# A change to a kernel

A Trainium2 kernel in Tile for eight cores. Each change is traced through the code before it is run; then its result is given, and at the end why.

## The inputs

From the reference program:

~~~python
D_MODEL = 1024
BATCH = 1
SEQ = 1024
DEPTH = 1
N_ATTN_HEADS = 8
HEAD_DIM = 64
ATTN_WIDTH = N_ATTN_HEADS * HEAD_DIM
N_CONV_GROUPS = 8
CONV_GROUP_DIM = 64
CONV_WIDTH = N_CONV_GROUPS * CONV_GROUP_DIM
CONV_KSIZE = 3
D_FF = 2816
Q_BLOCK = 128
N_SUBLAYERS = 3
N_MOD = 3
EPS = 1e-6
FFN_RES_WEIGHT = 0.5
MIX_IN_WIDTH = 3 * CONV_WIDTH + 3 * ATTN_WIDTH + 2 * D_MODEL
kernel_name = "hybrid_shortconv_stickbreaking_macaron_block"
_drawn_inputs = setup_float32
def setup_float32(seed: int = 0) -> dict:
    key = jax.random.key(0)
    ks = jax.random.split(key, 24)
    f32 = jnp.float32
    L, D = DEPTH, D_MODEL
    def nrm(k, shape, s):
        return jax.random.normal(k, shape, f32) * s
    return {
        "x": nrm(ks[0], (BATCH, SEQ, D), 1.0),
        "c": nrm(ks[1], (BATCH, D), 1.0),
        "w_ada": nrm(ks[2], (L, D, N_SUBLAYERS * N_MOD * D), 0.5 * D ** -0.5),
        "b_ada": nrm(ks[3], (L, N_SUBLAYERS * N_MOD * D), 0.02),
        "norm1_g": 1.0 + nrm(ks[4], (L, D), 0.02),
        "ffn1_w_gu": nrm(ks[5], (L, D, 2 * D_FF), D ** -0.5),
        "ffn1_w_down": nrm(ks[6], (L, D_FF, D), D_FF ** -0.5),
        "norm2_g": 1.0 + nrm(ks[7], (L, D), 0.02),
        "w_mix_in": nrm(ks[8], (L, D, MIX_IN_WIDTH), D ** -0.5),
        "b_merge": nrm(ks[9], (L, 2, D), 0.02),
        "conv_w": nrm(ks[10], (L, CONV_KSIZE, CONV_WIDTH), CONV_KSIZE ** -0.5),
        "w_conv_out": nrm(ks[11], (L, CONV_WIDTH, D), CONV_WIDTH ** -0.5),
        "w_attn_out": nrm(ks[12], (L, ATTN_WIDTH, D), ATTN_WIDTH ** -0.5),
        "w_out": nrm(ks[13], (L, D, D), D ** -0.5),
        "norm3_g": 1.0 + nrm(ks[14], (L, D), 0.02),
        "ffn2_w_gu": nrm(ks[15], (L, D, 2 * D_FF), D ** -0.5),
        "ffn2_w_down": nrm(ks[16], (L, D_FF, D), D_FF ** -0.5),
        "final_g": 1.0 + nrm(ks[17], (D,), 0.02),
    }
def setup_float32(seed=0):
    import zlib
    import numpy as np
    out = dict(_drawn_inputs(seed))
    spreads = {}
    factors = {'norm1_g': 8.0,
     'norm2_g': 7.217,
     'b_merge': 8.0,
     'norm3_g': 64.0,
     'final_g': 8.093,
     'w_attn_out': 3.04}
    for name, (base, spread) in spreads.items():
        noise = np.random.default_rng([zlib.crc32(name.encode()), seed]).standard_normal(out[name].shape)
        drawn = base * np.exp(spread * noise) if base else spread * noise
        out[name] = __import__('jax').numpy.asarray(drawn.astype(out[name].dtype))
    for name, factor in factors.items():
        out[name] = (out[name] * factor).astype(out[name].dtype)
    return out
def setup_inputs():
    return {k: jnp.asarray(v).astype(jnp.bfloat16) for k, v in setup_float32(0).items()}
~~~

## The kernel

This version passes the check below.

~~~python
import contextlib
import itertools
import concourse.bass as bass
import concourse.tile as tile
from concourse import mybir
BF = mybir.dt.bfloat16
F32 = mybir.dt.float32
ALU = mybir.AluOpType
AF = mybir.ActivationFunctionType
AX = mybir.AxisListType
GROUPS = [list(range(8))]
ALL = ("core_a", "core_b", "hbm")
P = 128
H = 64
EPS = 1e-6
HS = 2816 // 8
HT = ((0, 128), (128, 128), (256, 96))
NEG = -1.0e30
def input_shard_spec():
    return {
        "x": (None, ALL, None),
        "c": (None, ALL),
        "w_ada": (None, ALL, None),
        "ffn1_w_down": (None, ALL, None),
        "ffn2_w_down": (None, ALL, None),
    }
def kernel(tc, ins, outs):
    nc = tc.nc
    pid = nc.sync.partition_id()
    pidv = nc.vector.partition_id()
    pidg = nc.gpsimd.partition_id()
    paced = []
    def load(out, in_, depth=0, eng=None, after=None):
        i = (eng or nc.sync).dma_start(out=out, in_=in_)
        prev = [after] if after is not None else []
        if depth:
            if len(paced) >= depth:
                prev.append(paced[-depth])
            paced.append(i)
        for p in prev:
            tc.add_manual_dep(i.ins, p.ins.name,
                              mybir.DependencyInfo(mybir.DependencyClass.Sync, mybir.DependencyReason.DATA),
                              reason="pace weight loads")
        return i
    with (
        tc.sbuf_pool(name="wp", bufs=1) as wp,
        tc.sbuf_pool(name="ap", bufs=1) as ap,
        tc.sbuf_pool(name="sp", bufs=3) as sp,
        tc.psum_pool(name="pb", bufs=4) as pb,
        tc.psum_pool(name="pa", bufs=2) as pa,
        tc.manual_schedule(engines={mybir.EngineType.PE, mybir.EngineType.Activation, mybir.EngineType.DVE,
                                    mybir.EngineType.SP}),
    ):
        sent_by = {}
        order = []
        @contextlib.contextmanager
        def exchange(name, dst, sems, hold=None):
            if hold is not None:
                tc.hold_ready_signals(GROUPS, sent_by[hold].ins, stream=name)
            with tc.collective(replica_groups=GROUPS, shared_outs=[d[:] for d in dst], sems=sems, stream=name) as cc:
                with tc.issue_after(sent_by[order[-1]].ins) if order else contextlib.nullcontext():
                    yield cc
            sent_by[name] = cc.last_trigger
            order.append(name)
        def b1(name, shape=None, dt=F32):
            return pb.tile(shape or [P, 512], dt, name=name, tag="b1")
        def b2(name):
            return pa.tile([P, 1024], F32, name=name, tag="b2")
        xr = ap.tile([P, 1024], BF, name="xr", tag="t0")
        for c in range(2):
            load(xr[:, c * 512:(c + 1) * 512], ins["x"][0, :, c * 512:(c + 1) * 512])
        craw = ap.tile([P, 1], BF, name="craw")
        load(craw[:], ins["c"][0, :].rearrange("(p o) -> p o", o=1))
        wada = wp.tile([P, 9216], BF, name="wada", tag="Wg")
        load(wada[:, 0:2048], ins["w_ada"][0, :, 0:2048])
        vec = ap.tile([P, P], BF, name="vec")
        load(vec[0:72, :], ins["b_ada"][0, :].rearrange("(j p) -> j p", p=P))
        for i, nm in enumerate(("norm1_g", "norm2_g", "norm3_g")):
            load(vec[72 + 8 * i:80 + 8 * i, :], ins[nm][0, :].rearrange("(j p) -> j p", p=P))
        load(vec[96:112, :], ins["b_merge"][0, :, :].rearrange("t (j p) -> (t j) p", p=P), eng=nc.gpsimd)
        load(vec[112:124, :], ins["conv_w"][0, :, :].rearrange("t (j p) -> (t j) p", p=P), eng=nc.gpsimd)
        fgr = ap.tile([8, P], BF, name="fgr")
        load(fgr[:], ins["final_g"][:].rearrange("(j p) -> j p", p=P), eng=nc.gpsimd)
        def load_gu(nm, tag, depth=0):
            w = wp.tile([P, 8, 2, HS], BF, name=nm + "_s", tag=tag)
            src = ins[nm][0, :, :].rearrange("(k p) (g n) -> p k g n", p=P, g=2)
            for k in range(8):
                load(w[:, k, :, :], src[:, k, :, bass.ds(pid * HS, HS)], depth)
            return w
        def load_dn(nm, tag, depth=0):
            w = wp.tile([P, 3, 1024], BF, name=nm + "_s", tag=tag)
            src = ins[nm][0, :, :]
            for t in range(2):
                load(w[:, t, :], src[t * P:(t + 1) * P, :], depth)
            load(w[0:96, 2, :], src[256:352, :], depth)
            return w
        D = 3
        wgu1 = load_gu("ffn1_w_gu", "wgu1")
        wd1 = load_dn("ffn1_w_down", "wd1", D)
        for i in range(2048, 9216, 1024):
            load(wada[:, i:i + 1024], ins["w_ada"][0, :, i:i + 1024], D)
        ident = ap.tile([P, P], BF, name="ident")
        nc.gpsimd.memset(ident[:], 0.0)
        nc.gpsimd.affine_select(out=ident[:], in_=ident[:], pattern=[[-1, P]], compare_op=ALU.not_equal,
                                fill=1.0, base=0, channel_multiplier=1)
        nhalf = ap.tile([P, 1], F32, name="nhalf")
        nc.vector.memset(nhalf[:], -0.5)
        epst = ap.tile([P, 1], F32, name="epst")
        nc.vector.memset(epst[:], EPS)
        ones = ap.tile([P, P], BF, name="ones")
        nc.vector.memset(ones[:], 1.0)
        neg1 = ap.tile([P, P], BF, name="neg1")
        nc.vector.memset(neg1[:], -1.0)
        zer = ap.tile([P, P], BF, name="zer")
        nc.vector.memset(zer[:], 0.0)
        hsel = ap.tile([P, 2], F32, name="hsel")
        nc.vector.memset(hsel[:], 0.0)
        nc.vector.memset(hsel[0:64, 0:1], 1.0)
        nc.vector.memset(hsel[64:128, 1:2], 1.0)
        hmask = ap.tile([P, 1], F32, name="hmask")
        nc.vector.tensor_copy(hmask[:], hsel[:, bass.ds(pidv % 2, 1)])
        halo = ap.tile([P, 9, 8], F32, name="halo")
        nc.vector.memset(halo[:, 0, :], 0.0)
        tri = ap.tile([P, P], BF, name="tri")
        nc.gpsimd.affine_select(out=tri[:], in_=neg1[:], pattern=[[-1, P]], compare_op=ALU.is_gt,
                                fill=0.0, base=0, channel_multiplier=1)
        maskn = ap.tile([P, P], BF, name="maskn")
        nc.gpsimd.affine_select(out=maskn[:], in_=zer[:], pattern=[[1, P]], compare_op=ALU.is_gt,
                                fill=NEG, base=0, channel_multiplier=-1)
        scr = ap.tile([P, 1], F32, name="scr")
        def warm(n, bank=b1):
            ps = bank("warm")
            for i in range(n):
                nc.tensor.matmul(ps[:, 0:512].rearrange("p (a b) -> p a b", a=4), lhsT=zer[:],
                                 rhs=zer[:].unsqueeze(1).broadcast_to([P, 4, P]), start=True, stop=True)
        vecT = ap.tile([P, 124], F32, name="vecT")
        mod = ap.tile([P, 72], F32, name="mod")
        def ada_mm(lo, hi, tag):
            ps = b1("psada" + tag)
            for j in range(lo, hi):
                nc.tensor.matmul(ps[:, 2 * (j - lo):2 * (j - lo) + 2], lhsT=wada[:, j * P:(j + 1) * P], rhs=chl[:],
                                 start=True, stop=True)
            return lo, hi, tag, ps
        def ada_send(lo, hi, tag, ps, hold=None):
            n = hi - lo
            mine = ap.tile([P, n], F32, name="mine" + tag)
            mr = nc.vector.tensor_reduce(mine[:], ps[:, 0:2 * n].rearrange("p (n t) -> p n t", t=2), AX.X, ALU.add)
            every = ap.tile([P, 8, n], F32, name="every" + tag)
            with exchange("ada" + tag, [every], 1, hold) as cc:
                recv = cc.sems[0]
                inc = cc.remote_dma_broadcast_einops(every[:], mine[:], remote_sem=recv, repeat="R p f -> S p R f")
                cc.wait_inc(recv, inc, acquire=[every[:]])
            return lo, hi, every, mr
        def ada_sum(lo, hi, every, sent):
            red = ap.tile([P, hi - lo], F32, name="red%d" % lo)
            nc.vector.tensor_reduce(red[:], every[:].rearrange("p r f -> p f r"), AX.X, ALU.add)
            nc.vector.tensor_tensor(mod[:, lo:hi], red[:], vecT[:, lo:hi], ALU.add)
        def gscale(i):
            gs = ap.tile([P, 8], F32, name="gs%d" % i)
            nc.vector.scalar_tensor_tensor(gs[:], in0=mod[:, 24 * i + 8:24 * i + 16], scalar=1.0,
                                           in1=vecT[:, 72 + 8 * i:80 + 8 * i], op0=ALU.add, op1=ALU.mult)
            return gs
        def gate_half(i):
            gh = ap.tile([P, 8], F32, name="gh%d" % i)
            nc.vector.tensor_scalar(gh[:], mod[:, 24 * i + 16:24 * i + 24], 0.5, None, ALU.mult)
            return gh
        nc.scalar.activation(scr[:], epst[:], AF.Silu)
        junk = sp.tile([P, 1024], BF, name="junk", tag="w2", bufs=2)
        ssq = ap.tile([P, 2], F32, name="ssq")
        nc.scalar.activation(junk[:, 512:1024], xr[:, 512:1024], AF.Square, accum_out=ssq[:, 1:2])
        nc.vector.tensor_tensor_reduce(junk[:, 0:512], xr[:, 0:512], xr[:, 0:512], 1.0, 0.0, ALU.mult, ALU.add, ssq[:, 0:1])
        ms = ap.tile([P, 1], F32, name="ms")
        nc.vector.tensor_tensor(ms[:], ssq[:, 0:1], ssq[:, 1:2], ALU.add)
        nc.vector.tensor_scalar(ms[:], ms[:], 1.0 / 1024, EPS, ALU.mult, ALU.add)
        inv1 = ap.tile([P, 1], F32, name="inv1")
        nc.gpsimd.tensor_tensor(inv1[:], ms[:], nhalf[:], ALU.pow)
        warm(9)
        cact = ap.tile([P, 1], F32, name="cact")
        nc.scalar.activation(cact[:], craw[:], AF.Silu)
        chl = ap.tile([P, 2], BF, name="chl")
        nc.vector.tensor_copy(chl[:, 0:1], cact[:])
        nc.vector.tensor_tensor(chl[:, 1:2], cact[:], chl[:, 0:1], ALU.subtract)
        ada_a = ada_mm(0, 16, "a")
        psv = b1("psv", [P, P], BF)
        nc.tensor.transpose(psv[:, 0:124], vec[0:124, :], ident[0:124, 0:124])
        xn = ap.tile([P, 1024], BF, name="xn", tag="t1")
        nc.vector.tensor_scalar(xn[:], xr[:], inv1[:, 0:1], None, ALU.mult)
        ada_a = ada_send(*ada_a)
        nc.vector.tensor_copy(vecT[:], psv[:, 0:124])
        xnT = ap.tile([P, 8, P], BF, name="xnT", tag="t2")
        xnf = xnT[:].rearrange("p a b -> p (a b)")
        for c in range(2):
            pst = b1("pst", [P, 512], BF)
            for d in range(4):
                nc.tensor.transpose(pst[:, d * P:(d + 1) * P], xn[:, (4 * c + d) * P:(4 * c + d + 1) * P], ident[:])
            (nc.vector.tensor_copy, nc.scalar.copy)[c](xnf[:, c * 512:(c + 1) * 512], pst[:])
        xT = ap.tile([P, 8, P], BF, name="xT")
        pst2 = b1("pst2", [P, 1024], BF)
        for d in range(8):
            nc.tensor.transpose(pst2[:, d * P:(d + 1) * P], xr[:, d * P:(d + 1) * P], ident[:])
        nc.scalar.copy(xT[:].rearrange("p a b -> p (a b)"), pst2[:])
        psf = b1("psf", [P, 8], BF)
        nc.tensor.transpose(psf[:], fgr[:], ident[0:8, 0:8])
        ada_sum(*ada_a)
        gs1 = gscale(0)
        fgT = ap.tile([P, 8], F32, name="fgT")
        nc.vector.tensor_copy(fgT[:], psf[:])
        warm(4)
        def gather(src, dst, n, chunks, name, hold=None):
            m = 8 // chunks
            with exchange(name, [dst[:, n, :, :, :]], chunks, hold) as cc:
                incs = []
                for i in range(chunks):
                    s = slice(i * m, (i + 1) * m)
                    incs.append(cc.remote_dma_broadcast_einops(
                        dst[:, n, s, :, :], src[:, s, n * H:(n + 1) * H], remote_sem=cc.sems[i],
                        repeat="R p k f -> S p k R f"))
                for i in range(chunks):
                    cc.wait_inc(cc.sems[i], incs[i], acquire=[dst[:, n, i * m:(i + 1) * m, :, :]])
        xna = ap.tile([P, 2, 8, 8, H], BF, name="xna", tag="A2")
        gather(xnT, xna, 0, 4, "xg0")
        scp = ap.tile([P, 1], F32, name="scp")
        with tc.issue_after(sent_by["xg0"].ins):
            nc.gpsimd.tensor_copy(scp[:], hsel[:, bass.ds(pidg % 2, 1)])
        def mod1(n, k):
            v = xna[:, n, k, :, :].rearrange("p r f -> p (r f)")
            nc.vector.tensor_scalar(v, v, gs1[:, k:k + 1], mod[:, k:k + 1], ALU.mult, ALU.add)
        def table(func, after):
            nc.scalar.activation(scr[0:after.shape[0], :], after, func, scale=0.0, bias=epst[0:after.shape[0], :])
        def rows(n):
            return slice(n * H, (n + 1) * H)
        def cols(v, m, f):
            return v.unsqueeze(2).broadcast_to([P, m, f])
        def gate_up(u, wgu, hT, n, t, hooks={}, split=1, bias=None):
            h0, hn = HT[t]
            pg, pu = b1("pg"), b1("pu")
            for g, ps in ((0, pg), (1, pu)):
                for k in range(8):
                    nc.tensor.matmul(ps[0:hn, :], lhsT=wgu[:, k, g, h0:h0 + hn],
                                     rhs=u[:, n, k, :, :].rearrange("p r f -> p (r f)"), start=k == 0, stop=k == 7)
                    if (g, k) in hooks:
                        hooks[g, k]()
            silu_mul(hT, n, t, pg, pu, bias, split)
        def silu_mul(hT, n, t, pg, pu, bias=None, split=1, inv=None):
            hn = HT[t][1]
            sg = sp.tile([P, 1024], F32, name="sg", tag="spf", bufs=2)
            f = H // split
            if inv is not None:
                nc.vector.tensor_tensor(sg[0:hn, 0:512], pg[0:hn, :], inv[0:hn, :], ALU.mult)
                nc.vector.tensor_tensor(sg[0:hn, 512:1024], pu[0:hn, :], inv[0:hn, :], ALU.mult)
                pg, pu = sg[:, 0:512], sg[:, 512:1024]
            for q in range(split):
                def part(v):
                    return v.rearrange("p (r f) -> p r f", f=H)[:, :, q * f:(q + 1) * f]
                o, g, u, s = part(hT[0:hn, t, n, :]), part(pg[0:hn, :]), part(pu[0:hn, :]), part(sg[0:hn, 0:512])
                if bias is None:
                    nc.scalar.activation(s, g, AF.Silu)
                    nc.vector.tensor_tensor(o, u, s, ALU.mult)
                else:
                    nc.scalar.activation(s, g, AF.Silu, bias=bias[0:hn, 2 * t:2 * t + 1])
                    nc.vector.scalar_tensor_tensor(o, in0=u, scalar=bias[0:hn, 2 * t + 1:2 * t + 2], in1=s,
                                                   op0=ALU.add, op1=ALU.mult)
        def gate_up_first(u, wgu, hT, ready=None, hook=None, bias=None, inv=None):
            ps = [[b1("pg"), b1("pu")] for t in range(2)]
            for k in range(8):
                if ready is not None:
                    ready(k)
                for t in range(2):
                    for g in range(2):
                        nc.tensor.matmul(ps[t][g][:], lhsT=wgu[:, k, g, t * P:(t + 1) * P],
                                         rhs=u[:, 0, k, :, :].rearrange("p r f -> p (r f)"), start=k == 0, stop=k == 7)
                if hook is not None:
                    hook(k)
            for t in range(2):
                silu_mul(hT, 0, t, *ps[t], bias=bias, inv=inv)
            pgu = b2("pgu")
            for g in range(2):
                for k in range(8):
                    nc.tensor.matmul(pgu[0:96, g * 512:(g + 1) * 512], lhsT=wgu[:, k, g, 256:352],
                                     rhs=u[:, 0, k, :, :].rearrange("p r f -> p (r f)"), start=k == 0, stop=k == 7)
            silu_mul(hT, 0, 2, pgu[:, 0:512], pgu[:, 512:1024], bias=bias, inv=inv)
        def down(hT, wd, rv, n, name, hold, hooks={}, f=H):
            copies = []
            with exchange(name, [rv], 48 if name == "d10" else 8, hold) as cc:
                incs = []
                pds = {}
                def mm(d, ts):
                    if d not in pds:
                        pds[d] = b1("pd", [P, 8, f])
                    for t in ts:
                        hn = HT[t][1]
                        nc.tensor.matmul(pds[d][:], lhsT=wd[0:hn, t, d * P:(d + 1) * P], rhs=hT[0:hn, t, n, :].rearrange("p (r f) -> p r f", f=H)[:, :, 0:f],
                                         start=t == 0, stop=t == 2)
                for d in range(4):
                    mm(d, (0, 1))
                for d in range(8):
                    mm(d, (2,) if d < 4 else (0, 1, 2))
                    pd = pds[d]
                    part = sp.tile([P, 8, f], BF, name="part", tag="part", bufs=8)
                    copies.append(nc.scalar.copy(part[:], pd[:]))
                    incs.append(cc.remote_dma_broadcast_einops(
                        rv[:, d, :, :], part[:], remote_sem=cc.sems[d], rearrange="R p S f -> S p R f"))
                    if d in hooks:
                        hooks[d]()
                for d in range(8):
                    cc.wait_inc(cc.sems[d], incs[d], acquire=[rv[:, d, :, :]])
            return copies
        def residual(rs, rv, h, hprev, gh, sq, ds):
            f = rs.stop - rs.start
            def add(d, ysum):
                nc.vector.scalar_tensor_tensor(h[:, d, rs], in0=ysum[:], scalar=gh[:, d:d + 1],
                                               in1=hprev[:, d, rs], op0=ALU.mult, op1=ALU.add)
                if d % 2 and sq is not None:
                    nc.scalar.activation(sq[:, d - 1:d + 1, 0:f], h[:, d - 1:d + 1, rs], AF.Square)
            last = None
            for d in ds:
                ysum = sp.tile([P, f], F32, name="ysum", tag="ysum", bufs=3)
                nc.vector.tensor_reduce(ysum[:], rv[:, d, :, :].rearrange("p r f -> p f r"), AX.X, ALU.add)
                if last is not None:
                    add(*last)
                last = (d, ysum)
            add(*last)
        def residual_pe(n, recv, h, hprev, gh, sq, d0):
            ys = b1("ys", [P, 2, H])
            for d in range(2):
                for i in range(8):
                    nc.tensor.matmul(ys[:, d, :], lhsT=ident[:], rhs=recv[:, n, d0 + d, i, :], start=i == 0, stop=i == 7)
            def rest():
                for d in range(2):
                    nc.vector.scalar_tensor_tensor(h[:, d0 + d, rows(n)], in0=ys[:, d, :], scalar=gh[:, d0 + d:d0 + d + 1],
                                                   in1=hprev[:, d0 + d, rows(n)], op0=ALU.mult, op1=ALU.add)
                nc.scalar.activation(sq[:, d0:d0 + 2, :], h[:, d0:d0 + 2, rows(n)], AF.Square)
            return rest
        def new_sq():
            return sp.tile([P, 8, H], BF, name="sq", tag="sq", bufs=2)
        def scaled(h, gs, rs):
            f = rs.stop - rs.start
            t = sp.tile([P, 8, f], F32, name="hn", tag="w2", bufs=2)
            nc.vector.tensor_tensor(t[:], h[:, :, rs], cols(gs[:], 8, f), ALU.mult)
            return t
        def inverse_rms(sq, inv, rs, after=None):
            f = rs.stop - rs.start
            pss = b2("pss")
            for d in range(8):
                nc.tensor.matmul(pss[:, 0:f], lhsT=ones[:], rhs=sq[:, d, :], start=d == 0, stop=d == 7)
            rt = sp.tile([P, H], F32, name="rt", tag="rt", bufs=2)
            nc.scalar.activation(rt[:, 0:f], pss[:, 0:f], AF.Sqrt, scale=1.0 / 1024, bias=epst[:])
            if after is not None:
                table(after, rt[:, 0:1])
            nc.vector.reciprocal(inv[:, rs], rt[:, 0:f])
        def modulated(n, t, inv, i, u, m=4):
            for c in range(0, 8, m):
                uc = u[:, c:c + m, rows(n)]
                w = uc
                if i is not None:
                    w = sp.tile([P, m, H], F32, name="mw", tag="ccs", bufs=2)[:]
                nc.vector.tensor_tensor(w, t[:, c:c + m, :], inv[:, rows(n)].unsqueeze(1).broadcast_to([P, m, H]), ALU.mult)
                if i is not None:
                    nc.vector.tensor_tensor(uc, w, cols(mod[:, 24 * i + c:24 * i + c + m], m, H), ALU.add)
        h1 = ap.tile([P, 8, P], F32, name="h1", tag="hA")
        u2 = ap.tile([P, 8, P], BF, name="u2", tag="umod")
        inv2 = ap.tile([P, P], F32, name="inv2")
        hT1 = ap.tile([P, 3, 2, 512], BF, name="hT1", tag="hT")
        recv1 = ap.tile([P, 2, 8, 8, H], BF, name="recv1", tag="A4")
        gate_up_first(xna, wgu1, hT1, ready=lambda k: mod1(0, k))
        ada_b = ada_send(*ada_mm(16, 72, "b"), hold="xg0")
        sent = ada_b[3]
        gather(xnT, xna, 1, 4, "xg1", "xg0")
        down(hT1, wd1, recv1[:, 0, :, :, :], 0, "d10", "xg0")
        ada_sum(*ada_b)
        gh1, gh2, gh3 = gate_half(0), gate_half(1), gate_half(2)
        gs2, gs3 = gscale(1), gscale(2)
        shl = ap.tile([P, 8, 2], BF, name="shl")
        nc.vector.tensor_copy(shl[:, :, 0], mod[:, 48:56])
        nc.vector.tensor_tensor(shl[:, :, 1], mod[:, 48:56], shl[:, :, 0], ALU.subtract)
        for k in range(8):
            mod1(1, k)
        gate_up(xna, wgu1, hT1, 1, 0)
        sq = new_sq()
        residual(rows(0), recv1[:, 0, :, :, :], h1, xT, gh1, sq, range(0, 4))
        gate_up(xna, wgu1, hT1, 1, 1)
        residual(rows(0), recv1[:, 0, :, :, :], h1, xT, gh1, sq, range(4, 8))
        hs = scaled(h1, gs2, rows(0))
        gate_up(xna, wgu1, hT1, 1, 2)
        table(AF.Sqrt, hT1[0:96, 2, 1, 0:1])
        def norm2_first():
            inverse_rms(sq, inv2, rows(0))
            modulated(0, hs, inv2, 1, u2)
        copies = down(hT1, wd1, recv1[:, 1, :, :, :], 1, "d11", "adab", {0: norm2_first})
        wmi = ins["w_mix_in"][0, :, :].rearrange("(k p) n -> p k n", p=P)
        wcv = wp.tile([P, 8, 1536], BF, name="wcv", tag="Wconv")
        for k in range(8):
            load(wcv[:, k, :], wmi[:, k, 0:1536], 2, after=sent if k == 1 else None)
        wqk = wp.tile([P, 8, 1024], BF, name="wqk", tag="Wqkv_a")
        for k in range(8):
            load(wqk[:, k, :], wmi[:, k, 1536:2560], D)
        wv = wp.tile([P, 8, 512], BF, name="wv", tag="Wqkv_b")
        for k in range(0, 8, 2):
            load(wv[:, k:k + 2, :], wmi[:, k:k + 2, 2560:3072], D, after=copies[7] if k == 4 else None)
        wgt = wp.tile([P, 8, 2048], BF, name="wgt", tag="Wg")
        for g in range(2):
            for k in range(8):
                load(wgt[:, k, g * 1024:(g + 1) * 1024], wmi[:, k, 3072 + g * 1024:4096 + g * 1024], D,
                     )
        def column(ps, w, c0, c, n):
            for k in range(8):
                nc.tensor.matmul(ps[:, c, :], lhsT=w[:, k, c0 + c * P:c0 + (c + 1) * P],
                                 rhs=u2[:, k, rows(n)], start=k == 0, stop=k == 7)
        vc = ap.tile([P, 4, P + 2], F32, name="vc")
        cbs = ap.tile([P, 4, P], F32, name="cbs")
        def conv_steps(n):
            pcc = b1("pcc", [P, 8, H])
            for c in range(8):
                column(pcc, wcv, 512, c, n)
            ccs = sp.tile([P, 4, H], F32, name="ccs", tag="ccs", bufs=2)
            nc.scalar.copy(ccs[:], pcc[:, 0:4, :])
            yield lambda: nc.vector.tensor_tensor(vc[:, :, 2 + n * H:2 + (n + 1) * H], pcc[:, 4:8, :], ccs[:], ALU.mult)
            pcb = b1("pcb", [P, 4, H])
            for c in range(4):
                column(pcb, wcv, 0, c, n)
                if c == 3:
                    nc.scalar.copy(cbs[:, :, rows(n)], pcb[:])
                yield
        th = ap.tile([P, 16, P], F32, name="th")
        def gate_steps(n):
            for g in range(2):
                pgt = b1("pgt", [P, 8, H])
                for c in range(8):
                    column(pgt, wgt, g * 1024, c, n)
                    if c == 7:
                        yield lambda g=g, pgt=pgt: nc.vector.tensor_tensor(
                            th[:, 8 * g:8 * g + 8, rows(n)], pgt[:], cols(vecT[:, 96 + 8 * g:104 + 8 * g], 8, H), ALU.add)
                    else:
                        yield
        def gate_tanh(gs, n):
            t = th[:, gs, rows(n)]
            nc.scalar.activation(t, t, AF.Tanh, scale=0.5)
        qks = ap.tile([P, 2, 4, 2, P], BF, name="qks", tag="hB")
        def qk_in(n):
            ps = [b1("pqk", [P, 4, H]) for g in range(2)]
            for g in (1, 0):
                for c in range(4):
                    column(ps[g], wqk, 512 * g, c, n)
                    yield
            nc.scalar.copy(qks[:, 1, :, :, rows(n)], ps[1][:].unsqueeze(2).broadcast_to([P, 4, 2, H]))
            nc.vector.tensor_copy(qks[:, 0, :, :, rows(n)], ps[0][:].unsqueeze(2).broadcast_to([P, 4, 2, H]))
        def step(g, n):
            for _ in range(n):
                next(g, None)
        sq = new_sq()
        conv0 = conv_steps(0)
        vc0 = next(conv0)
        residual(rows(1), recv1[:, 1, :, :, :], h1, xT, gh1, sq, range(4))
        rest = residual_pe(1, recv1, h1, xT, gh1, sq, 4)
        step(conv0, 2)
        rest()
        rest = residual_pe(1, recv1, h1, xT, gh1, sq, 6)
        step(conv0, 3)
        rest()
        hs = scaled(h1, gs2, rows(1))
        qk0 = qk_in(0)
        step(qk0, 2)
        inverse_rms(sq, inv2, rows(1), AF.Softplus)
        step(qk0, 6)
        modulated(1, hs, inv2, 1, u2)
        vc0()
        step(qk0, 1)
        for _ in qk_in(1):
            pass
        pv = b1("pv")
        for k in range(8):
            nc.tensor.matmul(pv[:], lhsT=u2[:, k, :], rhs=wv[:, k, :], start=k == 0, stop=k == 7)
        vs = ap.tile([P, 8, 64], BF, name="vs")
        vsc = nc.vector.tensor_copy(vs[:].rearrange("p a b -> p (a b)"), pv[:])
        qt = ap.tile([P, 8, P], BF, name="qt", tag="t0")
        kt = ap.tile([P, 8, P], BF, name="kt", tag="t1")
        vh = ap.tile([P, 8, 64], BF, name="vh")
        with exchange("qkv", [qt, kt, vh], 3, "d10") as cc:
            incs = []
            for i, (dst, src) in enumerate(((kt, qks[:, 1, :, :, :]), (qt, qks[:, 0, :, :, :]), (vh, vs[:]))):
                s = src.rearrange("p c t f -> p (c t) f") if i < 2 else src
                incs.append(cc.remote_dma_broadcast_einops(dst[:], s, remote_sem=cc.sems[i], rearrange="R p S f -> S p R f"))
            for i, dst in enumerate((kt, qt, vh)):
                cc.wait_inc(cc.sems[i], incs[i], acquire=[dst[:]])
        woo = ap.tile([P, 2, 4, 1024], BF, name="woo", tag="A2")
        wco, wao = woo[:, 0, :, :], woo[:, 1, :, :]
        for w, nm in ((wco, "w_conv_out"), (wao, "w_attn_out")):
            src = ins[nm][0, :, :].rearrange("(k p) n -> p k n", p=P)
            for k in range(4):
                load(w[:, k, :], src[:, k, :], 4, after=vsc if (nm, k) == ("w_conv_out", 0) else None)
        wgu2 = load_gu("ffn2_w_gu", "Wqkv_a", 5)
        wout = [wp.tile([P, 4, 1024], BF, name="wout0", tag="wgu1"), wp.tile([P, 4, 1024], BF, name="wout1", tag="wd1")]
        src = ins["w_out"][0, :, :].rearrange("(k p) n -> p k n", p=P)
        for k in range(8):
            load(wout[k // 4][:, k % 4, :], src[:, k, :], 4)
        wd2 = load_dn("ffn2_w_down", "Wqkv_b", 4)
        qf = qt[:].rearrange("p r f -> p (r f)")
        kz = ap.tile([P, 1024], BF, name="kz", tag="t2")
        nc.vector.tensor_scalar(kz[:], kt[:].rearrange("p r f -> p (r f)"), hmask[:, 0:1], None, ALU.mult)
        conv1 = conv_steps(1)
        next(conv1)()
        for _ in conv1:
            pass
        hal = ap.tile([P, 4, 2], F32, name="hal")
        nc.vector.tensor_copy(hal[:], vc[:, :, P:P + 2])
        with exchange("halo", [halo[:, 1:9, :]], 1, "d11") as cc:
            i0 = cc.remote_dma_broadcast_einops(halo[:, 1:9, :], hal[:].rearrange("p a b -> p (a b)"),
                                                remote_sem=cc.sems[0], repeat="R p f -> S p R f")
            cc.wait_inc(cc.sems[0], i0, acquire=[halo[:, 1:9, :]])
        vv = ap.tile([P, 8, 2, 64], BF, name="vv")
        for i in range(2):
            nc.vector.tensor_copy(vv[:, :, i, :], vh[:])
        def banks(lo):
            return [(a, b) for a, b in ((lo, 512), (max(lo, 512), 1024)) if a < b]
        def segs(lo):
            return [(lo, lo + P)] + banks(lo + P)
        tris = ap.tile([P, 8192], BF, name="tris", tag="A4")
        spo = [sum(1024 - i * P for i in range(j)) - j * P for j in range(8)]
        sao = [4608 + sum(896 - i * P for i in range(j)) - (j + 1) * P for j in range(7)]
        att = wp.tile([P, 4608 + 4 * 1024], BF, name="att", tag="Wconv")
        def spt(j, a, b):
            return tris[:, spo[j] + a:spo[j] + b]
        def sall(j, a, b):
            return tris[:, sao[j] + a:sao[j] + b]
        def dt(j, a, b):
            return att[:, spo[j] + a:spo[j] + b]
        fill = itertools.chain(gate_steps(0), gate_steps(1))
        late = []
        def gates(n):
            for _ in range(n):
                evac = next(fill, None)
                if evac is not None:
                    late.append(evac)
        def evacuate():
            while late:
                late.pop(0)()
        ct = [sp.tile([P, 4, P], F32, name="ct", tag="w2", bufs=2) for i in range(2)]
        yc = ap.tile([P, 4, P], BF, name="yc")
        def tap(i):
            w = vecT[:, 112 + 4 * i:116 + 4 * i].unsqueeze(2).broadcast_to([P, 4, P])
            return nc.gpsimd.tensor_tensor(ct[min(i, 1)][:], vc[:, :, i:P + i], w, ALU.mult)
        def first():
            nc.gpsimd.tensor_copy(vc[:, :, 0:2], halo[:, bass.ds(pidg, 1), :].rearrange("p o (a b) -> p (o a) b", a=4))
            return tap(0)
        def acc():
            return nc.gpsimd.tensor_tensor(ct[0][:], ct[0][:], ct[1][:], ALU.add)
        conv_ops = [first, lambda: tap(1), acc, lambda: tap(2), acc]
        conv_done = []
        def pool_after(cast):
            with tc.issue_after(cast.ins):
                conv_done.append(conv_ops.pop(0)())
        for j in range(7, -1, -1):
            lo = j * P
            ps = b2("pz")
            for a, b in segs(lo):
                diag = a == lo
                nc.tensor.matmul(ps[:, a:b], lhsT=kz[:, lo:lo + P], rhs=qf[:, a:b], start=True, stop=not diag)
                if diag:
                    nc.tensor.matmul(ps[:, a:b], lhsT=ident[:], rhs=maskn[:], start=False, stop=True)
            spf = sp.tile([P, 1024], F32, name="spf", tag="spf", bufs=2)
            nc.scalar.activation(spf[:, lo:1024], ps[:, lo:1024], AF.Softplus, scale=0.125)
            nc.vector.scalar_tensor_tensor(dt(j, lo, 1024), in0=ps[:, lo:1024], scalar=0.125, in1=spf[:, lo:1024],
                                           op0=ALU.mult, op1=ALU.subtract)
            evacuate()
            with tc.issue_after(conv_done[-1].ins) if conv_done else contextlib.nullcontext():
                cast = nc.gpsimd.tensor_copy(spt(j, lo, 1024), spf[:, lo:1024])
            if j > 0:
                nc.vector.tensor_copy(sall(j - 1, lo, lo + P), spt(j, lo, lo + P))
                if j < 7:
                    nc.vector.tensor_tensor(sall(j - 1, lo + P, 1024), sall(j, lo + P, 1024), spt(j, lo + P, 1024), ALU.add)
            if j < 5:
                pool_after(cast)
            gates((0, 2, 2, 3, 4, 5, 4, 0)[7 - j])
        table(AF.Exp, spf[:, 0:1])
        po = [b1("po0"), b1("po1")]
        for n in range(2):
            nc.tensor.matmul(po[n][:], lhsT=zer[:], rhs=qf[:, n * 512:(n + 1) * 512], start=True, stop=False)
        def shift_bias(ts, psb):
            for t in ts:
                h0, hn = HT[t]
                for g in range(2):
                    for k in range(8):
                        nc.tensor.matmul(psb[0:hn, 2 * t + g, :], lhsT=wgu2[:, k, g, h0:h0 + hn], rhs=shl[:, k, :],
                                         start=k == 0, stop=k == 7)
        walk = (5, 4, 3, 2, 1, 0, 6, 7)
        def exponent(i):
            j = walk[i]
            lo = j * P
            ps = b2("pe")
            for a, b in segs(lo):
                if a > lo:
                    nc.tensor.matmul(ps[:, a:b], lhsT=neg1[:], rhs=sall(j, a, b), start=True, stop=False)
                nc.tensor.matmul(ps[:, a:b], lhsT=tri[:], rhs=spt(j, a, b), start=a == lo, stop=True)
            at = att[:, 4608 + (i % 4) * 1024:5632 + (i % 4) * 1024]
            arg = sp.tile([P, 1024], F32, name="arg", tag="spf", bufs=2)
            nc.vector.tensor_tensor(arg[:, lo:1024], ps[:, lo:1024], dt(j, lo, 1024), ALU.add)
            nc.scalar.activation(at[:, lo:1024], arg[:, lo:1024], AF.Exp)
            return at
        def weighted(i, at):
            j = walk[i]
            for a, b in banks(j * P):
                n = a // 512
                nc.tensor.matmul(po[n][:, a - n * 512:b - n * 512], lhsT=vv[:, j, :, :].rearrange("p a b -> p (a b)"),
                                 rhs=at[:, a:b], start=False, stop=j == (0, 7)[n])
        gate_tanh(slice(0, 16), 0)
        ats = [exponent(0)]
        gates(5)
        ats.append(exponent(1))
        evacuate()
        for i in range(2, 8):
            gates((1, 1, 1, 1, 1, 2)[i - 2])
            ats.append(exponent(i))
            weighted(i - 2, ats[i - 2])
            if i == 3:
                gate_tanh(slice(0, 8), 1)
        evacuate()
        psb = pa.tile([P, 6, 2], F32, name="psb", tag="b2")
        shift_bias((2,), psb)
        weighted(6, ats[6])
        with tc.issue_after(conv_done[-1].ins):
            nc.gpsimd.tensor_tensor(yc[:], cbs[:], ct[0][:], ALU.mult)
        def outproj(w, y, n, d0, name):
            ps = b1(name, [P, 4, H])
            for d in range(4):
                for k in range(4):
                    nc.tensor.matmul(ps[:, d, :], lhsT=w[:, k, (d0 + d) * P:(d0 + d + 1) * P], rhs=y[:, k, rows(n)],
                                     start=k == 0, stop=k == 3)
            return ps
        def gated(g, d0, ps, n):
            t = th[:, 8 * g + d0:8 * g + d0 + 4, rows(n)]
            nc.vector.scalar_tensor_tensor(t, in0=t, scalar=1.0, in1=ps[:], op0=ALU.add, op1=ALU.mult)
        def conv_out(n):
            for d0 in (0, 4):
                gated(0, d0, outproj(wco, yc, n, d0, "pya"), n)
        os_ = ap.tile([P, 8, P], BF, name="os_", tag="t2")
        of = os_[:].rearrange("p a b -> p (a b)")
        nc.scalar.copy(of[:, 0:512], po[0][:])
        weighted(7, ats[7])
        nc.vector.tensor_copy(of[:, 512:1024], po[1][:])
        gate_tanh(slice(8, 16), 1)
        og = ap.tile([P, 8, P], BF, name="og", tag="t0")
        with exchange("og", [og], 1) as cc:
            i0 = cc.remote_dma_broadcast_einops(og[:], os_[:], remote_sem=cc.sems[0], rearrange="R p S f -> S p R f")
            cc.wait_inc(cc.sems[0], i0, acquire=[og[:]])
        og2 = ap.tile([P, 4, P], BF, name="og2")
        ogv = og[:].rearrange("p (a t) f -> p a t f", t=2)
        conv_out(0)
        nc.vector.tensor_copy(og2[0:64, :, :], ogv[0:64, :, 0, :])
        nc.vector.tensor_copy(og2[64:128, :, :], ogv[64:128, :, 1, :])
        conv_out(1)
        bias3 = ap.tile([P, 6], F32, name="bias3")
        shift_bias((0, 1), psb)
        h2 = ap.tile([P, 8, P], F32, name="h2", tag="hB")
        inv3 = ap.tile([P, P], F32, name="inv3")
        u3 = ap.tile([P, 8, P], BF, name="u3", tag="t0")
        u3a = wp.tile([P, 2, 8, 8, H], BF, name="u3a", tag="Wconv")
        mg = ap.tile([P, 8, P], BF, name="mg", tag="t1")
        def merged(n, d0):
            gated(1, d0, outproj(wao, og2, n, d0, "pyb"), n)
            (nc.vector, nc.gpsimd)[n].tensor_tensor(mg[:, d0:d0 + 4, rows(n)], th[:, d0:d0 + 4, rows(n)], th[:, 8 + d0:12 + d0, rows(n)], ALU.add)
        hs1 = sp.tile([P, 8, H], F32, name="hn", tag="w2", bufs=2)
        inva = ap.tile([P, 8, H], F32, name="inva", tag="t2")
        sqs = [new_sq() for n in range(2)]
        def mixed(n, d0):
            pw = b1("pw", [P, 4, H])
            for d in range(d0, d0 + 4):
                for k in range(8):
                    nc.tensor.matmul(pw[:, d - d0, :], lhsT=wout[k // 4][:, k % 4, d * P:(d + 1) * P],
                                     rhs=mg[:, k, rows(n)], start=k == 0, stop=k == 7)
            hd = h2[:, d0:d0 + 4, rows(n)]
            def rest():
                w = sp.tile([P, 4, H], F32, name="rw", tag="ccs", bufs=2)
                nc.vector.tensor_tensor(w[:], pw[:], cols(gh2[:, d0:d0 + 4], 4, H), ALU.mult)
                nc.vector.tensor_tensor(hd, w[:], h1[:, d0:d0 + 4, rows(n)], ALU.add)
                nc.scalar.activation(sqs[n][:, d0:d0 + 4, :], hd, AF.Square)
            def scale():
                o = u3[:, d0:d0 + 4, rows(0)] if n == 0 else hs1[:, d0:d0 + 4, :]
                nc.vector.tensor_tensor(o, hd, cols(gs3[:, d0:d0 + 4], 4, H), ALU.mult)
            return rest, scale
        for n in range(2):
            for d0 in (0, 4):
                merged(n, d0)
        table(AF.Sqrt, mg[:, 0, 0:1])
        ms = [mixed(0, 0), mixed(0, 4)]
        for f in ms:
            f[0]()
            f[1]()
        gather(u3, u3a, 0, 4, "ug0", "og")
        ms = [mixed(1, 0), mixed(1, 4)]
        for f in ms:
            f[0]()
        inverse_rms(sqs[0], inv3, rows(0))
        with exchange("inv", [inva], 1, "og") as cc:
            i0 = cc.remote_dma_broadcast_einops(inva[:], inv3[:, rows(0)], remote_sem=cc.sems[0], repeat="R p f -> S p R f")
            cc.wait_inc(cc.sems[0], i0, acquire=[inva[:]])
        for f in ms:
            f[1]()
        nc.vector.tensor_reduce(bias3[:, 0:4], psb[:, 0:4, :], AX.X, ALU.add)
        nc.vector.tensor_reduce(bias3[0:96, 4:6], psb[0:96, 4:6, :], AX.X, ALU.add)
        hT2 = ap.tile([P, 3, 2, 512], BF, name="hT2", tag="hT")
        recv2 = ap.tile([P, 2, 8, 8, H], BF, name="recv2", tag="A4")
        h3 = ap.tile([P, 8, P], F32, name="h3", tag="hA")
        inv4 = ap.tile([P, P], F32, name="inv4")
        oT = ap.tile([P, 8, P], BF, name="oT", tag="t2")
        oall = [wp.tile([H, 8, 1024], BF, name="oall0", tag="Wg"), wp.tile([40, 8, 1024], BF, name="oall1", tag="Wconv"),
                wp.tile([24, 8, 1024], BF, name="oall2", tag="Wqkv_a")]
        outv = outs[0][0, :, :].rearrange("(r p) d -> p r d", p=P)
        def write_out(i, sq, rs, after=None):
            f = rs.stop - rs.start
            nc.vector.tensor_tensor(oT[:, :, rs], h3[:, :, rs], cols(fgT[:], 8, f), ALU.mult)
            pss = b2("pso")
            for d in range(8):
                nc.tensor.matmul(pss[0:f, 0:1], lhsT=sq[:, d, 0:f], rhs=ones[:, 0:1], start=d == 0, stop=d == 7)
            rt = sp.tile([P, H], F32, name="rt", tag="rt", bufs=2)
            nc.scalar.activation(rt[0:f, 0:1], pss[0:f, 0:1], AF.Sqrt, scale=1.0 / 1024, bias=epst[0:f, :])
            if after is not None:
                table(after, rt[0:f, 0:1])
            nc.vector.reciprocal(rt[0:f, 1:2], rt[0:f, 0:1])
            def send():
                orow = sp.tile([H, 1024], BF, name="orow", tag="w2", bufs=2)
                for c in range(2):
                    pt = b1("pt", [P, 512], BF)
                    for d in range(4):
                        nc.tensor.transpose(pt[0:f, d * P:(d + 1) * P], oT[:, 4 * c + d, rs], ident[:])
                    if c == 0:
                        nc.vector.tensor_scalar(orow[0:f, 0:512], pt[0:f, :], rt[0:f, 1:2], None, ALU.mult)
                    else:
                        nc.scalar.activation(orow[0:f, 512:1024], pt[0:f, :], AF.Copy, scale=rt[0:f, 1:2])
                with exchange("out%d" % i, [oall[i]], 1, "d21a" if i else "ug1") as cc:
                    i0 = cc.remote_dma_broadcast_einops(oall[i][:], orow[0:f, :], remote_sem=cc.sems[0], repeat="R p f -> S p R f")
                    cc.wait_inc(cc.sems[0], i0, acquire=[oall[i][:]])
                nc.sync.dma_start(out=outv[rs], in_=oall[i][:])
            return send
        F0 = 40
        F1 = H - F0
        r21 = recv2[:, 1, :, :, :].rearrange("p d r f -> p (d r f)")
        ra = r21[:, 0:64 * F0].rearrange("p (d r f) -> p d r f", d=8, r=8)
        rb = r21[:, 64 * F0:64 * H].rearrange("p (c r e f) -> p c r e f", c=4, r=8, e=2)
        def down_last(name, between):
            with exchange(name, [rb], 4, "ug1") as cc:
                incs = []
                for c in range(4):
                    pd = b1("pd", [P, 2, 8, F1])
                    for e in range(2):
                        d = 2 * c + e
                        for t in range(3):
                            hn = HT[t][1]
                            nc.tensor.matmul(pd[:, e, :, :], lhsT=wd2[0:hn, t, d * P:(d + 1) * P],
                                             rhs=hT2[0:hn, t, 1, :].rearrange("p (r f) -> p r f", f=H)[:, :, F0:H],
                                             start=t == 0, stop=t == 2)
                    part = sp.tile([P, 8, 2, F1], BF, name="part", tag="part", bufs=8)
                    nc.scalar.copy(part[:], pd[:].rearrange("p e r f -> p r e f"))
                    incs.append(cc.remote_dma_broadcast_einops(
                        rb[:, c, :, :, :], part[:], remote_sem=cc.sems[c], rearrange="R p S e f -> S p R e f"))
                    between(c)
                for c in range(4):
                    cc.wait_inc(cc.sems[c], incs[c], acquire=[rb[:, c, :, :, :]])
        def reduce_four(rs, d0, part, sq):
            f = rs.stop - rs.start
            ys = b1("ys", [P, 4, f])
            part(ys)
            w = sp.tile([P, 4, f], F32, name="rw", tag="ccs", bufs=2)
            nc.vector.tensor_tensor(w[:], ys[:], cols(gh3[:, d0:d0 + 4], 4, f), ALU.mult)
            nc.vector.tensor_tensor(h3[:, d0:d0 + 4, rs], w[:], h2[:, d0:d0 + 4, rs], ALU.add)
            nc.scalar.activation(sq[:, d0:d0 + 4, 0:f], h3[:, d0:d0 + 4, rs], AF.Square)
        def part0(ys):
            for d in range(4):
                for i in range(8):
                    nc.tensor.matmul(ys[:, d, :], lhsT=ident[:], rhs=ra[:, 4 + d, i, :], start=i == 0, stop=i == 7)
        def part1(c0):
            def run(ys):
                for c in range(2):
                    for i in range(8):
                        nc.tensor.matmul(ys[:, 2 * c:2 * c + 2, :].rearrange("p a b -> p (a b)"), lhsT=ident[:],
                                         rhs=rb[:, c0 + c, i, :, :].rearrange("p e f -> p (e f)"), start=i == 0, stop=i == 7)
            return run
        def norm3_rest(k):
            if k != 3:
                return
            inverse_rms(sqs[1], inv3, rows(1), AF.Silu)
            modulated(1, hs1, inv3, None, u3)
            gather(u3, u3a, 1, 4, "ug1", "og")
        gate_up_first(u3a, wgu2, hT2, hook=norm3_rest, bias=bias3, inv=inva[:].rearrange("p r f -> p (r f)"))
        down(hT2, wd2, recv2[:, 0, :, :, :], 0, "d20", "ug0")
        sq = new_sq()
        residual(rows(0), recv2[:, 0, :, :, :], h3, h2, gh3, sq, range(0, 8))
        gate_up(u3a, wgu2, hT2, 1, 0, bias=bias3)
        emits = []
        gate_up(u3a, wgu2, hT2, 1, 1, {(0, 3): lambda: emits.append(write_out(0, sq, rows(0), AF.Silu)),
                                       (1, 4): lambda: emits[0]()}, bias=bias3)
        gate_up(u3a, wgu2, hT2, 1, 2, split=2, bias=bias3)
        table(AF.Sqrt, hT2[0:96, 2, 1, 0:1])
        sq4 = [new_sq() for q in range(2)]
        q0, q1 = slice(H, H + F0), slice(H + F0, 2 * H)
        down(hT2, wd2, ra, 1, "d21a", "ug1", f=F0)
        down_last("d21b", lambda c: None)
        residual(q0, ra, h3, h2, gh3, None, range(4))
        nc.scalar.activation(sq4[0][:, 0:4, 0:F0], h3[:, 0:4, q0], AF.Square)
        reduce_four(q0, 4, part0, sq4[0])
        send0 = write_out(1, sq4[0], q0)
        reduce_four(q1, 0, part1(0), sq4[1])
        send0()
        reduce_four(q1, 4, part1(2), sq4[1])
        write_out(2, sq4[1], q1)()
~~~

## The check

Each version is built for the chip and then run in the instruction-level simulator with its race detector on. The run must end, and the outputs must be finite and agree with the reference within bounds. A version can fail by a data race, a semaphore race, a deadlock, NaN or inf, wrong values, a read of memory that it has not written, or a refusal by the build. The simulator fills memory that was never written with NaN and refuses most reads of bytes that still belong to an earlier tile. Tile gives a tile its slot at its first write; tiles of one tag take their slots in the order in which the code first writes them, while other ready work may be reordered; a deadlock over slots is found when the kernel is built.

## Change 1, to the kernel above

~~~diff
--- before.py
+++ after.py
@@ -349,14 +349,17 @@
                 table(after, rt[:, 0:1])
             nc.vector.reciprocal(inv[:, rs], rt[:, 0:f])
         def modulated(n, t, inv, i, u, m=4):
+            ws = []
             for c in range(0, 8, m):
-                uc = u[:, c:c + m, rows(n)]
-                w = uc
+                w = u[:, c:c + m, rows(n)]
                 if i is not None:
                     w = sp.tile([P, m, H], F32, name="mw", tag="ccs", bufs=2)[:]
                 nc.vector.tensor_tensor(w, t[:, c:c + m, :], inv[:, rows(n)].unsqueeze(1).broadcast_to([P, m, H]), ALU.mult)
+                ws.append(w)
+            for c in range(0, 8, m):
                 if i is not None:
-                    nc.vector.tensor_tensor(uc, w, cols(mod[:, 24 * i + c:24 * i + c + m], m, H), ALU.add)
+                    nc.vector.tensor_tensor(u[:, c:c + m, rows(n)], ws[c // m],
+                                            cols(mod[:, 24 * i + c:24 * i + c + m], m, H), ALU.add)
         h1 = ap.tile([P, 8, P], F32, name="h1", tag="hA")
         u2 = ap.tile([P, 8, P], BF, name="u2", tag="umod")
         inv2 = ap.tile([P, P], F32, name="inv2")
@@ -582,7 +585,7 @@
                     for k in range(8):
                         nc.tensor.matmul(psb[0:hn, 2 * t + g, :], lhsT=wgu2[:, k, g, h0:h0 + hn], rhs=shl[:, k, :],
                                          start=k == 0, stop=k == 7)
-        walk = (5, 4, 3, 2, 1, 0, 6, 7)
+        walk = (4, 3, 2, 1, 0, 5, 6, 7)
         def exponent(i):
             j = walk[i]
             lo = j * P
@@ -610,12 +613,12 @@
         for i in range(2, 8):
             gates((1, 1, 1, 1, 1, 2)[i - 2])
             ats.append(exponent(i))
+            if i == 7:
+                psb = pa.tile([P, 6, 2], F32, name="psb", tag="b2")
+                shift_bias((2,), psb)
             weighted(i - 2, ats[i - 2])
             if i == 3:
                 gate_tanh(slice(0, 8), 1)
-        evacuate()
-        psb = pa.tile([P, 6, 2], F32, name="psb", tag="b2")
-        shift_bias((2,), psb)
         weighted(6, ats[6])
         with tc.issue_after(conv_done[-1].ins):
             nc.gpsimd.tensor_tensor(yc[:], cbs[:], ct[0][:], ALU.mult)
@@ -637,6 +640,7 @@
         nc.scalar.copy(of[:, 0:512], po[0][:])
         weighted(7, ats[7])
         nc.vector.tensor_copy(of[:, 512:1024], po[1][:])
+        evacuate()
         gate_tanh(slice(8, 16), 1)
         og = ap.tile([P, 8, P], BF, name="og", tag="t0")
         with exchange("og", [og], 1) as cc:
@@ -798,7 +802,7 @@
         nc.scalar.activation(sq4[0][:, 0:4, 0:F0], h3[:, 0:4, q0], AF.Square)
         reduce_four(q0, 4, part0, sq4[0])
         send0 = write_out(1, sq4[0], q0)
+        send0()
         reduce_four(q1, 0, part1(0), sq4[1])
-        send0()
         reduce_four(q1, 4, part1(2), sq4[1])
         write_out(2, sq4[1], q1)()
~~~

### Trace

1. The hunks in order.
 - `modulated`: the two multiplies into `mw` tiles (pool `sp`, tag `ccs`, `bufs=2`) now both precede the two shift adds into `u`. The tiles are kept in `ws`.
 - `walk`: the visiting order becomes 4,3,2,1,0,5,6,7. It touches PSUM `po0`/`po1`, the four `att` slots and `stop` flags.
 - Exponent loop: `psb` (tag `b2`, two slots) and `shift_bias((2,), psb)` move into trip i=7, between `exponent(7)` and `weighted(5)`. The `evacuate()` after the loop goes away.
 - `evacuate()` reappears after the copy of `po[1]`, ahead of `gate_tanh(slice(8, 16), 1)`.
 - Tail: `send0()` moves ahead of `reduce_four(q1, 0, ...)`; tags `w2`, `b1` and exchange `out1`.

2. `modulated` with `i=None` (the norm3 call). For c=0 and c=4, `w` is the slice of `u` itself, the multiply writes it, and the second loop's body is skipped. Same bytes and same order as earlier; closed.

3. `modulated(0, hs, inv2, 1, u2)`, called from `norm2_first` as hook 0 in `down` "d11". With m=4, c takes 0 and 4, so two `mw` tiles are made. No earlier tile uses tag `ccs`: its other users are `ccs` in `conv_steps`, and `rw` in `mixed` and `reduce_four`, all later. mw(0) takes slot 0, mw(4) slot 1, then the adds read each. `ws[c // m]` is `ws[0]`, `ws[1]`, the right tiles. Both slots become free after the adds.

4. `modulated(1, hs, inv2, 1, u2)`. Question: are both `ccs` slots free here as well? The lines ahead are `conv0 = conv_steps(0)` and `vc0 = next(conv0)`. That first `next` runs `ccs = sp.tile([P, 4, H], F32, name="ccs", tag="ccs", bufs=2)` and `nc.scalar.copy(ccs[:], pcc[:, 0:4, :])`, and yields a lambda without calling it. The lambda holds the only read of that tile: `nc.vector.tensor_tensor(vc[...], pcc[:, 4:8, :], ccs[:], ALU.mult)`.

5. Who calls it? `step(conv0, 2)` and `step(conv0, 3)` advance the generator through `pcb` and discard what they get. The call is `vc0()`, printed directly after `modulated(1, hs, inv2, 1, u2)`. So the conv tile occupies one of the two slots through the whole of `modulated(1)`.

6. Slots by hand, after the change:
 - conv `ccs` is written by ScalarE: slot A, released only after `vc0()`'s VectorE multiply.
 - c=0: mw(0) is written by VectorE: slot B, released only after its add.
 - c=4: mw(4) needs a slot. A waits for `vc0()`'s multiply, B for the add of mw(0).
 Both releasing instructions are VectorE instructions that the code places after the write of mw(4).

7. Could VectorE run one of them first? `tc.manual_schedule(engines={... DVE ...})` names VectorE, so its instructions are taken to keep the code's order. The Trainium skill's PSUM page gives VectorE's queue as strict FIFO, so nothing overtakes on the chip either. The write of mw(4) waits for a slot, and the instructions that would free one wait behind it: a cycle. The implementation of `manual_schedule` is not printed; its name and the engine list are the basis for code order.

8. Check against the passing version: there mw(0) took B, and the add of mw(0) came next and freed B for mw(4). One free slot sufficed, with A held throughout. The count is consistent with a free-slot allocator, and the change raises the need from two live tiles to three.

9. `walk`. Bank n=0 of `po` receives j<4: the order is 3,2,1,0, ending with j=0, where `stop` is true. Bank n=1 receives every j: 4,3,2,1,0,5,6,7, ending with j=7, `stop` true. j=4 has lo=512, so `banks(512)` yields only (512,1024). The `att` slot i%4 is rewritten at i=4 by Exp after `weighted(0)` (issued in trip i=2); at i=7, after `weighted(3)` (trip 5). `po[0]`'s copy follows `weighted(6)`, and its last addition is index 4. The order is sound.

10. `psb` moved. Within i=7, `exponent(7)` takes its `pe` tile first, then `psb` takes the slot of pe(6), freed by exponent(6)'s VectorE add. That add needs pe(6)'s matmuls and an `arg` slot, freed by Exp(4); Exp(4) needs `weighted(0)`. All of these are ahead of `shift_bias` on TensorE, so there is no cycle. `wgu2` is loaded into `Wqkv_a` after `wqk`'s last reads in `qk_in(1)`, also earlier; `shl` is written long before. The b2 order stays pe(6), pe(7), psb, `pss`.

11. Late evacuation. Gate steps total 32: 20 in the score loop, 5 before `exponent(1)`, 7 in trips 2 to 7. Evacuations are due at 8, 16, 24 and 32. Numbers 8 and 16 go inside the score loop; 24 is drained by the `evacuate()` after `exponent(1)`, ahead of `gate_tanh(slice(0, 8), 1)` at i=3. Number 32 enters `late` at i=7 and drains at the new place, before `gate_tanh(slice(8, 16), 1)` reads those `th` bytes. Its `pgt` bank is held longer, but no `b1` tile is made before `conv_out(0)`. No stale read follows.

12. `send0()` earlier. `write_out(1, ...)` has already written `oT[:, :, q0]` and `rt`; `send` needs two `pt` banks and an `orow` from `w2`. Nothing it waits for lies in `reduce_four(q1, ...)`. The exchange `out1` holds on "d21a", already sent. This hunk stays harmless.

13. Weighing. Steps 9 to 12 leave no fault. Step 6 gives a slot cycle on tag `ccs`: three live tiles for two slots, with both releases queued behind the blocked write on an engine kept in code order. It does not depend on timing, and the build's slot allocation should find it before any simulation. The forecast is a deadlock.

Verdict before the run: it deadlocks (chance of passing: 4 in 100).

### Result

The version deadlocked.

~~~text
concourse.bass_interp.DeadlockException: Deadlock detected!
Tile og_1702 (needed by I-1704, InstRemoteDMABroadcastHostgenTriggerAnt from kernel.py::60) is waiting for a slot of tag 't0' of pool 'ap' (bufs=1); all of that tag's slots are held by qt_1087.
Tile mw_1001 (needed by I-1002, InstTensorTensor from kernel.py::357) is waiting for a slot of tag 'ccs' of pool 'sp' (bufs=2); all of that tag's slots are held by ccs_828, mw_999.
If the tiles on a line above must be live at the same time, raise bufs= for their tag or give some of them another tag.
Core 0, ins I-1003, InstTensorTensor from kernel.py::361 deadlocked waiting for instruction I-1002, InstTensorTensor from kernel.py::357 to start in instruction I-1003
Core 0, ins I-1004, InstTensorTensor from kernel.py::361 deadlocked waiting for instruction I-1002, InstTensorTensor from kernel.py::357 to complete in instruction I-1004
Core 0, ins I-1004, InstTensorTensor from kernel.py::361 deadlocked waiting for instruction I-1003, InstTensorTensor from kernel.py::361 to start in instruction I-1004
Core 0, ins I-1005, InstTensorTensor from kernel.py::420 deadlocked waiting for instruction I-1004, InstTensorTensor from kernel.py::361 to start in instruction I-1005
Core 0, ins I-1007, InstTensorCopy from kernel.py::449 deadlocked waiting for instruction I-1005, InstTensorTensor from kernel.py::420 to start in instruction I-1007
Core 0, ins I-1010, InstMatmult from kernel.py::410 deadlocked waiting for instruction I-1003, InstTensorTensor from kernel.py::361 to complete in instruction I-1010
Core 0, ins I-1011, InstMatmult from kernel.py::410 deadlocked waiting for instruction I-1003, InstTensorTensor from kernel.py::361 to complete in instruction I-1011
Core 0, ins I-1011, InstMatmult from kernel.py::410 deadlocked waiting for instruction I-1010, InstMatmult from kernel.py::410 to start in instruction I-1011
Core 0, ins I-1012, InstMatmult from kernel.py::410 d
~~~

## Trying a fix

Step 6 found it: `mw_1001` (I-1002) lacks a `ccs` slot; `ccs_828` and `mw_999` hold both. I-1003 is the add, I-1005 likely `vc0()`. The `og_1702` line likely follows. `vc0()` must precede the multiplies; that keeps the split and needs no third slot.

~~~diff
--- before.py
+++ after.py
@@ -466,6 +466,6 @@
         inverse_rms(sq, inv2, rows(1), AF.Softplus)
         step(qk0, 6)
+        vc0()
         modulated(1, hs, inv2, 1, u2)
-        vc0()
         step(qk0, 1)
         for _ in qk_in(1):
~~~

The conv multiply reads only `pcc` and `ccs`, both produced before this point, so it can free its slot ahead of the two `mw` writes. Two live tiles then fit `bufs=2`, and the bank of `pcc` is released earlier too. The other hunks were hidden by the deadlock; the moved `psb`, the late evacuation and the early `send0()` each keep their slot counts and data order. Little risk remains beyond an untested interaction there. Chance of passing: 92 in 100.

The patched version passed the check.

The run confirms that with `vc0()` ahead of `modulated(1, hs, inv2, 1, u2)` the build finds no slot cycle and the check passes; the patched version was not run on a chip. The patch cures the fault and keeps every hunk. It gives up the later place of the conv multiply, now queued ahead of the `mw` writes. `vc0()` could also stand right after `hs = scaled(h1, gs2, rows(1))`. The other hunks were not tested alone.

## Why change 1 failed

The rule: a tile takes its slot at its first write, so a write that finds all slots of its tag held waits until the last use of some holder is done; if the last use of every holder stands behind the write, here on an engine kept in code order, none of them can go. The first half comes from the check's text; the release after the last use is not stated there but fits the holders listed. Before the change, each add followed its own multiply, and in `modulated(1, hs, inv2, 1, u2)` the add of mw(0) freed the slot that mw(4) took.

On a chip. The build stops while the instructions are being ordered, so no program exists and nothing reaches a chip.

The trace in hindsight. Step 6 decided it: three live tiles of tag `ccs` against two slots, with both releases queued behind the blocked multiply. Recounted: gate steps 20 + 5 + 7 = 32, and `weighted(3)` issued in trip i=5.

Step 7 rested on the unprinted meaning of `manual_schedule`; the chain I-1002, I-1003, I-1004, I-1005 supports it. The hunks cleared in steps 9 to 12 remain in the patched version, which passed with them together in the simulator. The trace named no second fault, and did not mention the `t0` wait, likely a consequence, since it is gone in the patched version with no edit to that tag.

To carry over. When a change splits a loop so that all tiles of one tag are written before any is consumed, count the live tiles against `bufs`, including a tile of the same tag whose only reader sits in a deferred lambda called later on the same code-ordered engine.
